# A change to a kernel

A Trainium2 kernel in raw Bass. Each change is traced through the code before it is run; then its result is given, and at the end why.

## The inputs

From the reference program:

~~~python
D_MODEL = 1024
BATCH = 1
SEQ = 512
DEPTH = 2
CHUNK = 64
N_MEM = 256
N_MIXERS = 4
EPS = 1e-6
ROPE_THETA = 10000.0
A_EXPAND = 128
A_HEADS = D_MODEL // A_EXPAND
A_KDIM = A_EXPAND
A_VDIM = D_MODEL // A_HEADS
A_WIDTH = A_HEADS * A_KDIM
B_KERNEL = 31
B_WIDTH = D_MODEL
C_HEAD_DIM = 64
C_Q_HEADS = D_MODEL // C_HEAD_DIM
C_GROUP = 8
C_KV_HEADS = C_Q_HEADS // C_GROUP
C_WINDOW = 128
C_WINDOW_CHUNKS = C_WINDOW // CHUNK
C_Q_WIDTH = C_Q_HEADS * C_HEAD_DIM
C_KV_WIDTH = C_KV_HEADS * C_HEAD_DIM
D_HEAD_DIM = 64
D_HEADS = D_MODEL // D_HEAD_DIM
D_WIDTH = D_HEADS * D_HEAD_DIM
D_QBLOCK = 128
X_HEADS = 4
X_HEAD_DIM = 128
X_WIDTH = X_HEADS * X_HEAD_DIM
MIX_WIDTH = D_MODEL
OUT_IN = MIX_WIDTH + X_WIDTH
A_IN = 4 * A_WIDTH + X_WIDTH
B_IN = 2 * B_WIDTH + X_WIDTH
C_IN = C_Q_WIDTH + 2 * C_KV_WIDTH + X_WIDTH
D_IN = 3 * D_WIDTH + D_HEADS + X_WIDTH
FFN_HIDDEN = -(-8 * D_MODEL // (3 * 256)) * 256
kernel_name = "hybrid_interleaved_streaming_trunk"
~~~

The reference program's inputs, by name, type and shape:

~~~text
x: float32 [1, 512, 1024]
mem: float32 [1, 256, 1024]
positions: int32 [1, 512]
norm_mix_g: float32 [2, 1024]
norm_ffn_g: float32 [2, 1024]
w_out: float32 [2, 1536, 1024]
xattn_w_kv: float32 [2, 1024, 1024]
ffn_w_gu: float32 [2, 1024, 5632]
ffn_w_down: float32 [2, 2816, 1024]
mem_norm_g: float32 [1024]
final_norm_g: float32 [1024]
a_w_in: float32 [1, 1024, 4608]
a_b_in: float32 [1, 4608]
a_lb_table: float32 [3, 1024]
a_onorm_g: float32 [1, 128]
b_w_in: float32 [1, 1024, 2560]
b_b_in: float32 [1, 2560]
b_dw_w: float32 [1, 31, 1024]
b_dw_b: float32 [1, 1024]
b_ln_g: float32 [1, 1024]
b_ln_b: float32 [1, 1024]
c_w_in: float32 [0, 1024, 1792]
c_b_in: float32 [0, 1792]
c_sinks: float32 [0, 16]
d_w_in: float32 [0, 1024, 3600]
d_b_in: float32 [0, 3600]
~~~

## The kernel

This version passes the check below. Parts that the changes do not touch are left out, as marked.

~~~python
from contextlib import ExitStack
import concourse.bass as bass
from concourse import mybir
F32 = mybir.dt.float32
F32R = mybir.dt.float32r
U32 = mybir.dt.uint32
ALU = mybir.AluOpType
ACT = mybir.ActivationFunctionType
AX_X = mybir.AxisListType.X
P = 128
EPS = 1e-6
CHUNK = 1024
def trunk(nc, x, mem, g_mix, g_ffn, w_out, w_kv, w_gu, w_down, g_mem, g_fin,
          a_w, a_b, a_lb, a_on, b_w, b_b, b_dw, b_dwb, b_lng, b_lnb, out):
    S, D = x.shape[1], x.shape[2]
    M = mem.shape[1]
    KT = D // P
    ST = S // P
    MT = M // P
    XH = 4
    XW = XH * P
    NH = D // P
    FH = w_down.shape[1]
    FT = FH // P
    MIXT = KT + XH
    TAPS = b_dw.shape[1]
    PAD = TAPS - 1
    NLB = a_lb.shape[0]
    GT = 4
# ... lines 30 to 37 stand in the diff
        rounds.append([(pos + i, kind, c) for i, (kind, c) in enumerate(kinds)])
        pos += len(kinds)
    MID = KT // 2
    centre = [[]] * 5 + [[0, 1], [2, 3, 4], [5, 6]]
    pe_taps = [4, 3, 3, 3, 7, 8, 8, 8]
    sizes = [("kv0", 2 * XH), ("xq0", XH), ("val", 2 * GT), ("head", 3 * NH),
             ("out0", MIXT), ("gu0", 2 * FT), ("down0", FT),
             ("mix1", pos), ("out1", MIXT), ("gu1", 2 * FT), ("down1", FT)]
    first, NCH = {}, 0
    for name, n in sizes:
        first[name] = NCH
        NCH += n
    tile0, nt = {}, 0
    for name, n in (("kv0", XH), ("xq0", XH), ("head", 3 * NH), ("gu0", 2 * FT),
                    ("mix1", 2 * KT), ("gu1", 2 * FT)):
        tile0[name] = nt
        nt += n
    X_PAIRS = list(range(KT // 2, MIXT // 2))
    M_PAIRS = list(range(KT // 2))
    out_order = [[(g, k) for g in range(2) for k in X_PAIRS + M_PAIRS],
                 [(0, k) for k in X_PAIRS + M_PAIRS] + [(1, k) for k in X_PAIRS + M_PAIRS]]
    vec_rows, col, at = [], {}, 0
    for name, ap in (("mix0", g_mix[0]), ("mix1", g_mix[1]), ("ffn0", g_ffn[0]), ("ffn1", g_ffn[1]),
                     ("mem", g_mem), ("fin", g_fin), ("a_b", a_b[0]), ("lb0", a_lb[0]), ("lb1", a_lb[1]),
                     ("lb2", a_lb[2]), ("a_on", a_on[0])):
# ... lines 63 to 83 left out
    with ExitStack() as ctx:
# ... lines 85 to 94 left out
        def sem(name):
            return ctx.enter_context(nc.semaphore(name))
# ... lines 97 to 111 left out
        rinv = place("rinv", [P, S])
# ... lines 113 to 115 left out
        xgt = place("xgt", [P, 2, S])
        evt = place("evt", [P, 2, S])
        at_kv = where[0]
        KTs = [place("memK0", [P, XH, M])]
        VMs = [place("memV0", [P, MT, XW])]
        KTs.append(place("memK1", [P, XH, M], at=at_kv))
        VMs.append(place("memV1", [P, MT, XW], at=at_kv + 4 * XH * M))
        memN = place("memN", [P, KT, M])
# ... lines 124 to 144 left out
        prob = place("prob", [P, ST, M], at=at_heads + 4 * XH * S)
        probT = place("probT", [P, MT, S], at=at_heads + 4 * XH * S + 4 * ST * M)
        memH = place("memH", [P, KT, M], F32R, at=arena)
        memL = place("memL", [P, KT, M], F32R, at=arena + 4 * KT * M)
        mrow = place("mrow", [P, MT, D], at=arena + 8 * KT * M)
        xrow = place("xrow", [P, ST, D], at=arena + 8 * KT * M + 4 * MT * D)
        vrow = place("vrow", [P, 4, P], at=arena + 8 * KT * M + 4 * MT * D + 4 * ST * D)
# ... lines 152 to 173 left out
        ps = ctx.enter_context(nc.psum_tensor("ps", [P, 8, 512], F32))
# ... lines 175 to 184 left out
        lbc = sem("lbc")
        lbe = sem("lbe")
        x_tr = sem("x_tr")
        kv_done = sem("kv_done")
        x_upd = sem("x_upd")
        xg_ready, xg_hi, xg_lo = sem("xg_ready"), sem("xg_hi"), sem("xg_lo")
        sq_ready, sq_sum = sem("sq_ready"), sem("sq_sum")
        stat_done = sem("stat_done")
        ms_ready = sem("ms_ready")
        r_ready = sem("r_ready")
        xq_ready = sem("xq_ready")
        sc_done, mx_ready, p_exp, p_norm = sem("sc_done"), sem("mx_ready"), sem("p_exp"), sem("p_norm")
        p_inv = sem("p_inv")
        pt_done, pt_ready, xo_done, xo_hi, xo_lo = (sem("pt_done"), sem("pt_ready"), sem("xo_done"),
                                                    sem("xo_hi"), sem("xo_lo"))
        v_done = sem("v_done")
        hc_ready = sem("hc_ready")
        h_act = sem("h_act")
        k_ready = sem("k_ready")
        lv_ready, lv_done, lv_taken = sem("lv_ready"), sem("lv_done"), sem("lv_taken")
        t_ready = sem("t_ready")
        o_done, o_sq, o_stat, o_ms, o_inv = sem("o_done"), sem("o_sq"), sem("o_stat"), sem("o_ms"), sem("o_inv")
        o_step = sem("o_step")
        mix_lo = sem("mix_lo")
        mix_hi = sem("mix_hi")
        silu_ready = sem("silu_ready")
        act_step, act_lo = sem("act_step"), sem("act_lo")
# ... lines 212 to 218 stand in the diff
        c_mu, c_var, c_less = sem("c_mu"), sem("c_var"), sem("c_less")
        c_act, c_norm = sem("c_act"), sem("c_norm")
        f_y, f_tr, f_row, f_row2, s_out = sem("f_y"), sem("f_tr"), sem("f_row"), sem("f_row2"), sem("s_out")
        block = ctx.enter_context(nc.Block())
        HEADS_LOOP = (NH - 2) // 2
        def square_slot(k):
            return (sq if k % 4 < 2 else xgt)[:, k % 2, :]
        def tap_bank(r):
            return 7 if r == KT - 1 else 2 + r % 2
        def at_chunk(base, i=0, k=0):
            return base + i * k, base // 2 + i * (k // 2), base % 2
        @block.sync
        def _(sp):
            def fetch(n, source, shape):
                num, par = n
                if not isinstance(source.offset, int):
                    sp.lower_val(source.offset * 4)
                if not (isinstance(num, int) and num < 2):
                    sp.wait_ge(lo_ready, num - 1)
                sp.dma_start(raw[:, par, :].rearrange("p (k c) -> p k c", c=shape), source).then_inc(landed[par], 16)
            def columns(w, c0):
                return w.rearrange("(k p) c -> p k c", p=P)[:, :, bass.ds(c0, P)]
            def rows(w, k0, c0):
                return w.rearrange("(k p) c -> p k c", p=P)[:, bass.ds(k0, 2), c0:c0 + 512]
# ... lines 243 to 253 left out
            for layer in range(2):
                if layer == 0:
# ... lines 256 to 262 left out
                    with sp.Fori(0, NH // 2) as i:
                        for h in range(2):
                            for j, kind in enumerate((1, 0, 3)):
                                c = 3 * h + j
                                fetch((n + c + i * 6, c % 2), columns(a_w[0], kind * D + h * P + i * (2 * P)), P)
                else:
                    for r in range(KT):
                        for pos, kind, c in rounds[r]:
                            n = first["mix1"] + pos
                            if kind == "V":
                                fetch((n, n % 2), rows(w_kv[1], 2 * c, XW), 512)
                            elif kind == "K":
                                fetch((n, n % 2), columns(w_kv[1], c * P), P)
                            else:
                                fetch((n, n % 2), columns(b_w[0], {"gate": D, "value": 0, "q": 2 * D}[kind] + c * P), P)
# ... lines 278 to 300 left out
        def _(pool):
# ... lines 302 to 328 left out
            def lo(base, i=0, k=0):
                num, half, par = at_chunk(base, i, k)
                pool.wait_ge(hi_ready, num + 1)
# ... lines 332 to 368 left out
            def diagonals(r):
# ... lines 370 to 372 left out
                for dg, weights, at in ((dgH, cst, col["dw"]), (dgL, dwl, 0)):
                    w = weights[:, at:at + TAPS * KT].rearrange("p (t k) -> p t k", k=KT)[:, TAPS - n:, r:r + 1]
                    ins = nc.gpsimd.tensor_tensor(dg[:, r % 2, 0:n, :], ident[:, :].unsqueeze(1).broadcast_to([P, n, P]),
                                                  w.broadcast_to([P, n, P]), ALU.mult)
                ins.then_inc(c_diag, 1)
            diagonals(0)
            for r in range(KT):
                for pos, kind, c in rounds[r]:
                    lo(first["mix1"] + pos + 2)
                    if kind == "gate":
# ... lines 383 to 405 left out
        def _(act):
            def hi(base, i=0, k=0):
                num, half, par = at_chunk(base, i, k)
                if isinstance(num, int) and num >= NCH:
                    return
                act.wait_ge(landed[par], half * 16 + 16)
                if not isinstance(num, int) or num >= 2:
                    act.wait_ge(chunk_done, num - 1)
                nc.scalar.activation(wH[:, par, :], raw[:, par, :], ACT.Copy).then_inc(hi_ready, 1)
            def prep(norm, k):
                done = KT * norm + k
                if norm < 4:
                    act.wait_ge(xg_ready, done + 1)
                    nc.scalar.activation(xgH[:, k, :], xgt[:, k % 2, :], ACT.Copy).then_inc(xg_hi, 1)
# ... lines 420 to 428 left out
            def root(norm):
# ... lines 430 to 435 left out
                nc.scalar.activation(rinv[:, :], msq[:, :], ACT.Sqrt).then_inc(r_ready, 1)
            def attn_exp(layer, h):
                a = XH * layer + h
                act.wait_ge(mx_ready, a + 1)
                if a:
                    act.wait_ge(pt_done, a)
                for t in range(ST):
                    ins = nc.scalar.activation(prob[:, t, :], ps[:, 6 + t // 2, (t % 2) * M:(t % 2 + 1) * M], ACT.Exp,
                                               bias=small[:, 80 + t:81 + t], scale=XSCALE,
                                               accum_out=small[:, 84 + t:85 + t])
                ins.then_inc(p_exp, 1)
                if layer:
                    act.wait_ge(p_inv, h + 1)
                    for t in range(ST):
                        ins = nc.scalar.activation(prob[:, t, :], prob[:, t, :], ACT.Copy, scale=small[:, 92 + t:93 + t])
                    ins.then_inc(p_norm, 1)
            def attn_pt(layer, h):
# ... lines 453 to 456 left out
                nc.scalar.activation(probT[:, :, :], ps[:, 4:6, :], ACT.Copy).then_inc(pt_ready, 1)
            def attn_out(layer, h):
                a = XH * layer + h
                act.wait_ge(xo_done, a + 1)
                nc.scalar.activation(mixH[:, KT + h, :], ps[:, 4, :], ACT.Copy).then_inc(xo_hi, 1)
# ... lines 462 to 471 left out
            for k in range(KT):
                act.wait_ge(m_g, k + 1)
                nc.scalar.activation(memH[:, k, :], memN[:, k, :], ACT.Copy).then_inc(m_hi, 1)
# ... lines 475 to 479 left out
            for layer in range(2):
                if layer == 0:
# ... lines 482 to 490 left out
                    for h in range(XH):
                        attn_exp(0, h)
# ... lines 493 to 495 left out
                        attn_out(0, h)
                    def head_out(h):
                        act.wait_ge(o_done, h + 1)
                        nc.scalar.activation(osq[:, :], ps[:, 4, :], ACT.Square).then_inc(o_sq, 1)
                        act.wait_ge(o_ms, h + 1)
                        nc.scalar.activation(oinv[:, :], oinv[:, :], ACT.Sqrt).then_inc(o_inv, 1)
                    def head(b, i=0, k=0):
                        h, q = b + i * k, b % 2
                        if b >= 2:
                            head_out(h - 2)
                        for j, (func, dst, c) in enumerate(((ACT.Sigmoid, fb, 1), (ACT.Silu, qb, 0), (ACT.Silu, gb, 3))):
                            hi(first["head"] + 3 * b + j + 2, i, 3 * k)
                            if b >= 2 and j == 0:
                                act.wait_ge(lv_taken, (h - 1) * LV)
                            if b >= 2 and j == 2:
                                act.wait_ge(mix_lo, h - 1)
                            if j == 0:
                                act.wait_ge(hc_ready, h + 1)
                            act.wait_ge(tile_free, tile0["head"] + 3 * h + j + 1)
                            nc.scalar.activation(dst[:, q, :], evt[:, (b + j) % 2, :], func,
                                                 bias=hc[:, q, c:c + 1]).then_inc(h_act, 1)
                    head(0)
                    head(1)
                    with act.Fori(0, HEADS_LOOP) as i:
                        head(2, i, 2)
# ... lines 521 to 527 stand in the diff
                        act.wait_ge(c_cent, k + 1)
                        if k >= 4:
                            act.wait_ge(c_sqs, max(k - 4, 1))
                        nc.scalar.activation(square_slot(k), y[:, k, :], ACT.Square).then_inc(c_sq, 1)
                    for r in range(KT):
                        for pos, kind, c in rounds[r]:
# ... lines 534 to 543 stand in the diff
                            if kind == "value":
                                if r == 0:
                                    root(2)
                                act.wait_ge(tile_free, tile0["mix1"] + 2 * r + 1)
                                if r:
# ... lines 549 to 562 stand in the diff
                                for k in centre[r]:
                                    square(k)
                n = first[f"out{layer}"]
                NG = MIXT // 2
                for c in range(2 * NG):
                    if layer == 0 and c == 0:
                        head_out(NH - 2)
                    if layer == 0 and c == 3:
                        head_out(NH - 1)
                    hi(n + c + 2)
                    if layer == 1 and c == 0:
                        attn_pt(1, XH - 1)
                        square(KT - 1)
                        attn_out(1, XH - 1)
                    if layer == 1 and c == 1:
                        act.wait_ge(c_norm, 1)
                        nc.scalar.activation(rsd[:, :], msq[:, :], ACT.Sqrt).then_inc(c_act, 1)
                    if layer == 1 and 1 <= c <= 3:
                        for k in {1: range(0, 6), 2: range(6, 8), 3: range(0)}[c]:
                            act.wait_ge(c_norm, k + 2)
                            if k >= 2:
                                act.wait_ge(mix_lo, NH + k - 1)
                            nc.scalar.activation(evt[:, k % 2, :], xgt[:, k % 2, :], ACT.Silu,
                                                 scale=cst[:, col["lng"] + k:col["lng"] + k + 1],
                                                 bias=cst[:, col["lnb"] + k:col["lnb"] + k + 1]).then_inc(c_act, 1)
                            act.wait_ge(c_act, k + 2)
                            nc.scalar.activation(mixH[:, k, :], evt[:, k % 2, :], ACT.Copy).then_inc(mix_hi, 1)
                    for k in {NG - 1: (0, 1), NG: (2, 3), 2 * NG - 1: range(GT, KT)}.get(c, ()):
                        prep(2 * layer + 1, k)
                def ffn(b, i):
# ... lines 593 to 599 left out
                    nc.scalar.activation(xgt[:, 0, :], evt[:, 0, :], ACT.Silu).then_inc(silu_ready, 1)
# ... lines 601 to 623 left out
                if layer == 0:
                    for m in range(0, KT, KT // 2):
                        nc.scalar.activation(memH[:, m:m + KT // 2, :], memN[:, m:m + KT // 2, :],
                                             ACT.Copy).then_inc(m_hi, KT // 2)
            root(4)
            act.wait_ge(r_ready, 5)
            for t in range(ST):
                act.wait_ge(f_tr, KT)
                nc.scalar.activation(orow[:, t, GT * P:].rearrange("p (k c) -> p k c", c=P), ps[:, GT:KT, t * P:(t + 1) * P],
                                     ACT.Copy, scale=small[:, 68 + t:69 + t]).then_inc(f_row2, 1)
        @block.vector
        def _(dve):
# ... lines 636 to 641 left out
            def lo(base, i=0, k=0):
                num, half, par = at_chunk(base, i, k)
                if isinstance(num, int) and num >= NCH:
                    return
                dve.wait_ge(hi_ready, num + 1)
                V.tensor_tensor(wL[:, par, :], raw[:, par, :], wH[:, par, :].bitcast(F32),
                                ALU.subtract).then_inc(lo_ready, 1)
            def gain(norm, k):
                done = KT * norm + k
                if norm == 4:
                    dve.wait_ge(x_upd, done + 1)
                    V.tensor_scalar(yT[:, k, :], xT[:, k, :], cst[:, col["fin"] + k:col["fin"] + k + 1], None,
                                    ALU.mult).then_inc(f_y, 1)
# ... lines 655 to 660 left out
                V.tensor_scalar(xgt[:, k % 2, :], xT[:, k, :], cst[:, col[name] + k:col[name] + k + 1], None,
                                ALU.mult).then_inc(xg_ready, 1)
            def gain_lo(norm, k):
# ... lines 664 to 666 left out
                V.tensor_tensor(xgL[:, k, :], xgt[:, k % 2, :], xgH[:, k, :].bitcast(F32),
# ... lines 668 to 675 left out
            def mean_square(norm):
                dve.wait_ge(stat_done, norm + 1)
                if norm in (0, 4):
                    link(V.tensor_scalar(small[:, 64:64 + ST], ps[:, 7 if norm else 3, 0:ST], 1.0 / D, EPS, ALU.mult, ALU.add))
# ... lines 680 to 683 left out
                link(V.tensor_scalar(msq[:, :], ps[:, 4 if norm == 2 else 2, :], 1.0 / D, EPS, ALU.mult, ALU.add))
                V.reciprocal(msq[:, :], msq[:, :]).then_inc(ms_ready, 1)
            def scaled(par):
                return V.tensor_tensor(evt[:, par, :], ps[:, par, :], rinv[:, :], ALU.mult)
            def attn_max(layer, h):
                a = XH * layer + h
                dve.wait_ge(sc_done, a + 1)
                link(V.reduce_max(small[:, 88:88 + ST], ps[:, 6:8, :].rearrange("p b (t m) -> p (b t) m", m=M), AX_X))
                V.tensor_scalar(small[:, 80:80 + ST], small[:, 88:88 + ST], -XSCALE, None,
                                ALU.mult).then_inc(mx_ready, 1)
            def attn_norm(layer, h):
# ... lines 695 to 700 left out
                V.tensor_tensor(prob[:, :, :], prob[:, :, :],
                                small[:, 92:92 + ST].unsqueeze(2).broadcast_to([P, ST, M]),
                                ALU.mult).then_inc(p_norm, 1)
            def attn_lo(layer, h):
                a = XH * layer + h
                dve.wait_ge(xo_hi, a + 1)
                V.tensor_tensor(mixL[:, KT + h, :], ps[:, 4, :], mixH[:, KT + h, :].bitcast(F32),
                                ALU.subtract).then_inc(xo_lo, 1)
            dve.wait_ge(m_ss, MT)
            link(V.tensor_scalar(small[:, 2:2 + MT], small[:, 0:MT], 1.0 / D, EPS, ALU.mult, ALU.add))
# ... lines 711 to 714 left out
            for t in range(MT):
                V.tensor_scalar(mrow[:, t, :], mrow[:, t, :], small[:, 4 + t:5 + t], None, ALU.mult).then_inc(m_row, 1)
# ... lines 717 to 719 left out
            for k in range(KT):
                dve.wait_ge(m_tr, k + 1)
                V.tensor_scalar(memN[:, k, :], ps[:, 4 + k % 4, 0:M], cst[:, col["mem"] + k:col["mem"] + k + 1],
                                None, ALU.mult).then_inc(m_g, 1)
# ... lines 724 to 737 left out
            link(V.tensor_tensor(headc[:, 4, :], shifted[:, 0, :], top, ALU.mult))
            link(V.tensor_scalar(headc[:, 5, :], headc[:, 4, :], -1.0, 1.0, ALU.mult, ALU.add))
# ... lines 740 to 742 left out
            for c in range(2 * XH):
# ... lines 744 to 746 left out
                if c < XH:
                    V.tensor_copy(KTs[0][:, c, :], ps[:, c % 2, 0:M]).then_inc(tile_free, 1)
# ... lines 749 to 754 left out
            for layer in range(2):
                if layer == 0:
# ... lines 757 to 768 left out
                    for h in range(XH):
# ... lines 770 to 774 left out
                        if c % GT == GT - 1:
                            dve.wait_ge(chunk_done, n + c + 1)
                            for t in range(ST):
                                V.scalar_tensor_tensor(out=val[:, t, 512 * (c // GT):512 * (c // GT + 1)], in0=ps[:, t, :],
                                                       scalar=small[:, 68 + t:69 + t],
                                                       in1=vbias[:, 512 * (c // GT):512 * (c // GT + 1)],
                                                       op0=ALU.mult, op1=ALU.add).then_inc(v_done, 1)
                        attn_lo(0, h)
# ... lines 783 to 785 left out
                    def level(lv, h, q):
# ... lines 787 to 792 left out
                        if lv == 0:
                            V.tensor_tensor(A, A, fb[:, q, :], ALU.mult).then_inc(lv_ready, 1)
                        elif lv <= 8:
# ... lines 796 to 800 left out
                            V.tensor_tensor(Ao, Ao, T[:, :, 0:1].broadcast_to([P, nb, L]), ALU.mult)
                            ins = V.tensor_tensor(Be, Be, T[:, :, 1:2].broadcast_to([P, nb, L]), ALU.mult)
                            if lv <= 7:
                                ins = V.tensor_tensor(sums(lv), T[:, :, 0], T[:, :, 1], ALU.mult)
                            ins.then_inc(lv_ready, 1)
                        bank = ps[:, 6 + lv % 2, :]
                        if lv < MASKED:
                            V.copy_predicated(att_view(0, ST * P + P, ST), mask[:, lv, :].bitcast(U32).unsqueeze(1).broadcast_to([P, ST, P]),
                                              bank.rearrange("p (b t) -> p b t", t=P)).then_inc(lv_taken, 1)
                        elif lv == MASKED:
                            V.tensor_copy(att_view(P, 2 * (S + P), 2), bank[:, 0:2 * P].rearrange("p (b t) -> p b t", t=P)).then_inc(lv_taken, 1)
                        else:
                            V.tensor_copy(att[:, 0:2, 2 * P:4 * P], bank.rearrange("p (b t) -> p b t", t=2 * P)).then_inc(lv_taken, 1)
                    def att_view(offset, step, count):
                        return bass.AP(tensor=att[:, :, :].tensor, offset=offset, ap=[[ST * S, P], [step, count], [1, P]])
                    def out_ms(h):
                        dve.wait_ge(o_stat, h + 1)
                        V.tensor_scalar(oinv[:, :], ps[:, 5, :], 1.0 / P, EPS, ALU.mult, ALU.add).then_inc(o_step, 1)
                        dve.wait_ge(o_step, 4 * h + 1)
                        V.reciprocal(oinv[:, :], oinv[:, :]).then_inc(o_ms, 1)
                    def out_split(h, q):
                        dve.wait_ge(o_inv, h + 1)
                        V.tensor_tensor(mixt[:, :], ps[:, 4, :], oinv[:, :], ALU.mult).then_inc(o_step, 1)
                        dve.wait_ge(o_step, 4 * h + 2)
                        V.scalar_tensor_tensor(out=mixt[:, :], in0=mixt[:, :], scalar=cst[:, col["a_on"]:col["a_on"] + 1],
                                               in1=gb[:, q, :], op0=ALU.mult, op1=ALU.mult).then_inc(o_step, 1)
                        dve.wait_ge(o_step, 4 * h + 3)
                        V.tensor_scalar(mixH[:, bass.ds(h, 1), :], mixt[:, :].unsqueeze(1), 1.0, None, ALU.mult).then_inc(o_step, 1)
# ... lines 829 to 831 left out
                    def head(b, i=0, k=0):
# ... lines 833 to 835 left out
                        V.tensor_scalar(hc[:, q, :].unsqueeze(2), headc[:, :, bass.ds(h, 1)], 1.0, None, ALU.mult).then_inc(hc_ready, 1)
# ... lines 837 to 854 left out
                        V.tensor_scalar(vh[:, q, :, :], val[:, :, bass.ds(h * P, P)], 1.0, None, ALU.mult).then_inc(k_ready, 1)
                    def forget(h, q):
                        dve.wait_ge(hc_ready, h + 1)
                        dve.wait_ge(h_act, 3 * h + 1)
                        V.tensor_scalar(fb[:, q, :], fb[:, q, :], hc[:, q, 5:6], hc[:, q, 4:5], ALU.mult, ALU.add).then_inc(t_ready, 1)
                        dve.wait_ge(t_ready, h + 1)
                        V.tensor_scalar(kb[:, q, :], fb[:, q, :], -1.0, 1.0, ALU.mult, ALU.add)
# ... lines 862 to 866 left out
                else:
                    tapped = [0]
                    def taps(r, t0, t1):
                        for t in range(t0, t1):
                            w = cst[:, col["dw"] + t * KT + r:col["dw"] + t * KT + r + 1]
                            u = upad[:, t:t + S]
                            if t == 0:
                                b = col["dwb"] + r
                                ins = V.tensor_scalar(y[:, r, :], u, w, cst[:, b:b + 1], ALU.mult, ALU.add)
                            elif t == 1:
                                ins = V.tensor_scalar(y2[:, :], u, w, None, ALU.mult)
                            else:
                                dve.wait_ge(c_tap, tapped[0] - 1)
                                to = y2[:, :] if t % 2 else y[:, r, :]
                                ins = V.scalar_tensor_tensor(out=to, in0=u, scalar=w, in1=to, op0=ALU.mult, op1=ALU.add)
                            ins.then_inc(c_tap, 1)
                            tapped[0] += 1
                    def add_taps(r):
                        dve.wait_ge(c_tap, tapped[0])
                        dve.wait_ge(c_pe, r + 1)
                        V.tensor_tensor(y[:, r, :], ps[:, tap_bank(r), :], y[:, r, :], ALU.add).then_inc(c_y, 1)
                    mean_square(2)
                    dve.wait_ge(r_ready, 3)
                    dve.wait_ge(silu_ready, FT)
                    dve.wait_ge(s_zero, 2)
                    for r in range(KT):
                        n = first["mix1"] + rounds[r][0][0]
                        last = TAPS - pe_taps[r]
                        if r:
                            dve.wait_ge(c_sig, r)
                            dve.wait_ge(c_u, r)
                        dve.wait_ge(chunk_done, n + 1)
                        scaled(0).then_inc(tile_free, 1)
                        dve.wait_ge(chunk_done, n + 2)
# ... lines 901 to 908 stand in the diff
                            dve.wait_ge(c_ulo, r)
                        b = col["b_b"] + r
# ... lines 911 to 933 stand in the diff
                NG = MIXT // 2
                for c in range(2 * NG):
                    if layer == 0 and c < 3:
                        for lv in range(4 * c, min(4 * c + 4, LV)):
                            level(lv, NH - 1, (NH - 1) % 2)
                            if lv == 0:
                                out_ms(NH - 2)
                            if lv == 2:
                                out_split(NH - 2, NH % 2)
                    if layer == 0 and c == 3:
                        out_ms(NH - 1)
                        out_split(NH - 1, (NH - 1) % 2)
                    if c == 0:
                        dve.wait_ge(lo_ready, n + c + 2)
                    lo(n + c + 2)
                    if layer == 1 and c == 0:
                        add_taps(KT - 1)
                        dve.wait_ge(c_y, KT)
                        dve.wait_ge(c_sum, KT - 2)
                        V.tensor_tensor(ysum[:, :], ysum[:, :], y[:, KT - 1, :], ALU.add).then_inc(c_sum, 1)
                        dve.wait_ge(c_sum, KT - 1)
                        V.tensor_tensor(y[:, KT - 1, :], y[:, KT - 1, :], mid[:, :], ALU.subtract).then_inc(c_cent, 1)
                        dve.wait_ge(c_sq, KT)
                        dve.wait_ge(c_sqs, KT - 2)
                        V.tensor_tensor(sqsum[:, :], sqsum[:, :], square_slot(KT - 1), ALU.add).then_inc(c_sqs, 1)
                        attn_lo(1, XH - 1)
                        dve.wait_ge(c_mu, 1)
                        link(V.scalar_tensor_tensor(out=mu[:, :], in0=ps[:, 6, :], scalar=1.0 / D, in1=mid[:, :],
                                                    op0=ALU.mult, op1=ALU.subtract))
                        link(V.tensor_tensor(msq[:, :], mu[:, :], mu[:, :], ALU.mult))
                        dve.wait_ge(c_var, 1)
                        link(V.scalar_tensor_tensor(out=msq[:, :], in0=ps[:, 7, :], scalar=1.0 / D, in1=msq[:, :],
                                                    op0=ALU.mult, op1=ALU.subtract))
# ... lines 967 to 972 left out
                    if layer == 1 and 1 <= c <= 2:
                        for k in {1: range(0, 6), 2: range(6, 8)}[c]:
# ... lines 975 to 977 left out
                            V.tensor_tensor(xgt[:, k % 2, :], y[:, k, :], rsd[:, :], ALU.mult).then_inc(c_norm, 1)
# ... lines 979 to 992 left out
                def ffn(b, i):
# ... lines 994 to 1012 left out
                    V.tensor_tensor(xgt[:, 1, :], evt[:, 1, :], xgt[:, 0, :], ALU.mult).then_inc(act_step, 1)
                    dve.wait_ge(act_step, 2 * m + 1)
                    V.tensor_scalar(actH[:, bass.ds(j, 1), :], xgt[:, 1, :].unsqueeze(1), 1.0, None, ALU.mult).then_inc(act_step, 1)
                    dve.wait_ge(act_step, 2 * m + 2)
                    V.tensor_tensor(actL[:, bass.ds(j, 1), :], xgt[:, 1, :].unsqueeze(1), actH[:, bass.ds(j, 1), :].bitcast(F32),
# ... lines 1018 to 1042 left out
            for t in range(ST):
                V.tensor_scalar(orow[:, t, 0:GT * P].rearrange("p (k c) -> p k c", c=P), ps[:, 0:GT, t * P:(t + 1) * P],
                                small[:, 68 + t:69 + t], None, ALU.mult).then_inc(f_row, 1)
        @block.tensor
        def _(pe):
# ... lines 1048 to 1052 left out
            def tile_chunk(base, number, i=0, k=0, other=None, width=S, between=None, ready=None, bank=None):
                num, half, par = at_chunk(base, i, k)
                H, L = other or (xgH, xgL)
                if number is not None and (not isinstance(number, int) or number >= 2):
                    pe.wait_ge(tile_free, number - 1)
                bank = par if bank is None else bank
                pe.wait_ge(lo_ready, num + 1)
                for kt in range(KT):
                    if ready is not None:
                        pe.wait_ge(xg_lo, KT * ready + kt + 1)
                    w = slice(kt * P, (kt + 1) * P)
                    ins = exact(ps[:, bank, 0:width], (wH[:, par, w], wL[:, par, w]), (H[:, kt, :], L[:, kt, :]),
                                kt == 0, kt == KT - 1)
                    if kt == KT - 1:
                        ins.then_inc(chunk_done, 1)
                    if between is not None:
                        between(kt)
            def group_chunk(base, bank, acts, start, stop, i=0, k=0, between=None):
                num, half, par = at_chunk(base, i, k)
                pe.wait_ge(lo_ready, num + 1)
                for kk in range(2):
                    right = acts(kk)
                    for t in range(GT):
                        w = slice(kk * 512 + t * P, kk * 512 + (t + 1) * P)
                        ins = exact(ps[:, bank + t, :], (wH[:, par, w], wL[:, par, w]), right,
# ... lines 1078 to 1095 left out
            def attn_scores(layer, h):
                a = XH * layer + h
                pe.wait_ge(xq_ready, a + 1)
                if a:
                    pe.wait_ge(p_norm, a)
                for t in range(ST):
                    ins = mm(ps[:, 6 + t // 2, (t % 2) * M:(t % 2 + 1) * M], xq[:, h, t * P:(t + 1) * P], KTs[layer][:, h, :],
                             start=True, stop=True)
                ins.then_inc(sc_done, 1)
            def attn_turn(layer, h):
                a = XH * layer + h
                pe.wait_ge(p_norm, a + 1)
# ... lines 1108 to 1113 left out
            def attn_values(layer, h):
                a = XH * layer + h
                pe.wait_ge(pt_ready, a + 1)
                for m in range(MT):
                    ins = mm(ps[:, 4, :], VMs[layer][:, m, h * P:(h + 1) * P], probT[:, m, :], start=(m == 0), stop=(m == MT - 1))
                ins.then_inc(xo_done, 1)
# ... lines 1120 to 1144 left out
            def memory_values(num, c):
                pe.wait_ge(lo_ready, num + 1)
                par = num % 2
# ... lines 1148 to 1156 left out
            for c in range(2 * XH):
                if c < XH:
                    tile_chunk(n + c, tile0["kv0"] + c, other=(memH, memL), width=M)
# ... lines 1160 to 1169 left out
            for layer in range(2):
                if layer == 0:
                    n = first["xq0"]
                    for c in range(XH):
                        tile_chunk(n + c, tile0["xq0"] + c, ready=0 if c == 0 else None)
                        if c == 0:
                            stat(0)
                if layer == 0:
# ... lines 1178 to 1181 left out
                    for c in range(2 * GT):
# ... lines 1183 to 1198 left out
                        if c % 2:
                            attn_values(0, c // 2)
                    pe.wait_ge(v_done, 2 * ST)
                    pe.wait_ge(xo_lo, XH)
                    def level(lv, h, q, first_head):
# ... lines 1204 to 1210 left out
                        bank = ps[:, 6 + lv % 2, :]
                        A, B = qb[:, q, :], kb[:, q, :]
                        if lv < MASKED:
                            for b in range(ST):
                                f = slice(b * P, (b + 1) * P)
                                ins = mm(bank[:, f], B[:, f], A[:, f], start=True, stop=True)
                        elif lv == MASKED:
                            for b in range(2):
                                ins = mm(bank[:, b * P:(b + 1) * P], B[:, 2 * b * P:(2 * b + 1) * P],
                                         A[:, (2 * b + 1) * P:(2 * b + 2) * P], start=True, stop=True)
                        else:
                            for b in range(2):
                                ins = mm(bank[:, 2 * b * P:2 * (b + 1) * P], B[:, b * P:(b + 1) * P], A[:, 2 * P:4 * P],
# ... lines 1224 to 1243 left out
                            head_values(h - 1, 1 - b % 2, b == 1)
                    def head(b, i=0, k=0):
                        h = b + i * k
                        for j in range(3):
                            tile_chunk(first["head"] + 3 * b + j, tile0["head"] + 3 * h + j, i, 3 * k,
                                       between=lambda kt: places(4 * j + kt // 2, h, b) if kt % 2 else None)
                    head(0)
                    head(1)
                    with pe.Fori(0, HEADS_LOOP) as i:
                        head(2, i, 2)
                        head(3, i, 2)
                else:
                    pe.wait_ge(tile_free, tile0["mix1"])
                    for r in range(KT):
                        for pos, kind, c in rounds[r]:
                            num = first["mix1"] + pos
                            if kind in ("gate", "value"):
                                bank = int(kind == "value")
                                tile_chunk(num, tile0["mix1"] + 2 * r + bank, bank=bank, ready=2 if num == first["mix1"] else None)
                                if pos == 0:
                                    stat(2)
                                if kind == "gate" and r:
                                    tile_taps(r - 1)
                                if kind == "gate" and r > XH:
# ... lines 1268 to 1290 stand in the diff
                            mm(ps[:, 5, :], ones[:, :], ysum[:, :], start=True, stop=True).then_inc(c_mid_pe, 1)
                    pe.wait_ge(c_y, KT - 1)
                n = first[f"out{layer}"]
                NG = MIXT // 2
                pe.wait_ge(tile_free, tile0[f"gu{layer}"])
                for c, (g, kp) in enumerate(out_order[layer]):
                    if kp >= KT // 2 and (layer, c) != (1, 1):
                        pe.wait_ge(xo_lo, XH * layer + 2 * (kp - KT // 2) + 2)
                    elif kp < KT // 2:
                        pe.wait_ge(mix_lo, NH * layer + 2 * kp + 2)
                    beside = None
                    if layer == 0 and c < 3:
                        beside = lambda p: places(4 * c + p, NH, NH)
# ... lines 1304 to 1317 stand in the diff
                n = first[f"gu{layer}"]
                t0 = tile0[f"gu{layer}"]
                tile_chunk(n, t0, ready=2 * layer + 1)
                stat(2 * layer + 1)
                tile_chunk(n + 1, t0 + 1)
                with pe.Fori(0, FT - 1) as i:
                    tile_chunk(n + 2, t0 + 2 + 2 * i, i, 2)
                    tile_chunk(n + 3, t0 + 3 + 2 * i, i, 2)
                n = first[f"down{layer}"]
                pairs = FT // 2
                def hidden(kp):
                    return lambda kk: (actH[:, kp * 2 + kk, :], actL[:, kp * 2 + kk, :])
                def hidden_at(base, i):
                    return lambda kk: tuple(a[:, bass.ds(i * 4 + base + kk, 1), :].rearrange("p a s -> p (a s)") for a in (actH, actL))
                pe.wait_ge(tile_free, t0 + 2 * FT)
                pe.wait_ge(act_lo, FT * layer + FT - 1)
                group_chunk(n, 0, hidden(0), True, False)
                pe.wait_ge(act_lo, FT * layer + FT)
                group_chunk(n + 1, 0, hidden(1), False, False)
                with pe.Fori(0, (pairs - 3) // 2) as i:
                    group_chunk(n + 2, 0, hidden_at(4, i), False, False, i, 2)
                    group_chunk(n + 3, 0, hidden_at(6, i), False, False, i, 2)
                group_chunk(n + pairs - 1, 0, hidden(pairs - 1), False, True)
                group_chunk(n + pairs, GT, hidden(0), True, False)
# ... lines 1342 to 1359 left out
def kernel(**inputs):
# ... lines 1361 to 1365 left out
    for name in _INS:
        a = np.ascontiguousarray(inputs[name])
        arrays[f"in_{name}"] = a
        args.append(nc.dram_tensor(f"in_{name}", a.shape, mybir.dt.from_np(a.dtype), kind="ExternalInput").ap())
    shape = np.asarray(inputs["x"]).shape
    args.append(nc.dram_tensor("out_0", shape, F32, kind="ExternalOutput").ap())
# ... lines 1372 to 1374 left out
~~~

## The check

Each version is built for the chip and then run in the instruction-level simulator with its race detector on. The run must end, and the outputs must be finite and agree with the reference within bounds. A version can fail by a data race, a semaphore race, a deadlock, NaN or inf, wrong values, a read of memory that it has not written, or a refusal by the build. The simulator fills memory that was never written with NaN and refuses most reads of bytes that still belong to an earlier tile. The race detector takes semaphore waits and drains, with what follows from them, as order. Queue order serves between TensorE's matmuls and transposes, except in the row-tile case below; on another engine it does not order a compute instruction's write after an earlier compute instruction's read, whatever the distance. It also counts as data races, when nothing orders them, two engines on one PSUM bank and 32-partition quadrant, reads included; two matmuls from different row tiles of one tiling mode into one bank and quadrant; and two Pool instructions in which different Q7 cores both read or both write the same 16 partitions, the cores being counted from each operand's start partition. A wait on an engine's compute instruction covers its earlier compute instructions. Most reads of SBUF or PSUM bytes last written under another tensor's name are refused, padding included.

## Change 1, to the kernel above

~~~diff
--- before.py
+++ after.py
@@ -30,8 +30,8 @@
     LV = 10
     MASKED = 8
     XSCALE = float(P) ** -0.5
-    extra = [[("K", 0), ("K", 1), ("K", 2)], [("K", 3), ("q", 0), ("q", 1)], [("V", 0), ("V", 1), ("q", 2)],
-             [("V", 2), ("V", 3), ("q", 3)], [], [], [], []]
+    extra = [[(kv, k), ("q", c), (kv, k + 1)] for kv, k, c in (("K", 0, 0), ("K", 2, 1), ("V", 0, 2), ("V", 2, 3))]
+    extra += [[]] * (KT - XH)
     rounds, pos = [], 0
     for r in range(KT):
         kinds = [("gate", r), ("value", r)] + extra[r]
@@ -212,7 +212,7 @@
         c_sig, c_u, c_uhi, c_ulo, c_tap, c_y = (sem("c_sig"), sem("c_u"), sem("c_uhi"), sem("c_ulo"), sem("c_tap"),
                                                 sem("c_y"))
         c_dw, c_diag, c_pe = sem("c_dw"), sem("c_diag"), sem("c_pe")
-        e_free = sem("e_free")
+        k_free, q_free = sem("k_free"), sem("q_free")
         c_sum = sem("c_sum")
         c_mid_pe, c_mid = sem("c_mid_pe"), sem("c_mid")
         c_cent, c_sq, c_sqs = sem("c_cent"), sem("c_sq"), sem("c_sqs")
@@ -521,7 +521,7 @@
                         head(3, i, 2)
                 else:
                     def query_bias(c):
-                        act.wait_ge(e_free, XH + c + 1)
+                        act.wait_ge(q_free, c + 1)
                         b = col["b_b"] + 2 * KT + c
                         nc.scalar.activation(xq[:, c, :], xgt[:, c % 2, :], ACT.Identity, bias=cst[:, b:b + 1]).then_inc(xq_ready, 1)
                     def square(k):
@@ -534,10 +534,9 @@
                             hi(first["mix1"] + pos + 2)
                             if kind == "gate" and r > XH:
                                 attn_pt(1, r - XH - 1)
-                                attn_out(1, r - XH - 1)
                             if kind == "K":
                                 act.wait_ge(chunk_done, first["mix1"] + pos + 1)
-                                nc.scalar.activation(KTs[1][:, c, :], ps[:, 6 + c % 2, 0:M], ACT.Copy).then_inc(e_free, 1)
+                                nc.scalar.activation(KTs[1][:, c, :], ps[:, 6, 0:M], ACT.Copy).then_inc(k_free, 1)
                             if kind == "V" and c == XH - 1:
                                 act.wait_ge(chunk_done, first["mix1"] + pos + 1)
                                 nc.scalar.activation(VMs[1][:, :, :], ps[:, 4:4 + MT, :], ACT.Copy).then_inc(kv_done, 1)
@@ -549,14 +548,16 @@
                                     act.wait_ge(c_u, r)
                                 b = col["b_b"] + KT + r
                                 nc.scalar.activation(gate[:, :], evt[:, 0, :], ACT.Sigmoid, bias=cst[:, b:b + 1]).then_inc(c_sig, 1)
-                                if 2 <= r < 2 + XH:
-                                    query_bias(r - 2)
-                                if r >= XH:
-                                    attn_exp(1, r - XH)
+                                if 1 <= r <= XH:
+                                    query_bias(r - 1)
                                 act.wait_ge(c_u, r + 1)
                                 if r:
                                     act.wait_ge(c_pe, r)
                                 nc.scalar.activation(upH[:, :], upad[:, :], ACT.Copy).then_inc(c_uhi, 1)
+                                if r > XH:
+                                    attn_out(1, r - XH - 1)
+                                if r >= XH:
+                                    attn_exp(1, r - XH)
                                 if r == XH:
                                     act.wait_ge(c_mid_pe, 1)
                                     nc.scalar.activation(mid[:, :], ps[:, 5, :], ACT.Copy, scale=1.0 / (MID * P)).then_inc(c_mid, 1)
@@ -901,8 +902,6 @@
                         scaled(1).then_inc(tile_free, 1)
                         if r:
                             add_taps(r - 1)
-                        if r > XH:
-                            attn_lo(1, r - XH - 1)
                         dve.wait_ge(c_sig, r + 1)
                         dve.wait_ge(tile_free, tile0["mix1"] + 2 * r + 2)
                         if r:
@@ -911,23 +910,24 @@
                         V.scalar_tensor_tensor(out=upad[:, PAD:PAD + S], in0=evt[:, 1, :], scalar=cst[:, b:b + 1],
                                                in1=gate[:, :], op0=ALU.add, op1=ALU.mult).then_inc(c_u, 1)
                         dve.wait_ge(c_u, r + 1)
-                        taps(r, 0, 2)
+                        taps(r, 0, 4)
                         if r >= XH:
                             attn_max(1, r - XH)
-                        taps(r, 2, last // 2)
+                        taps(r, 4, 8)
+                        if r > XH:
+                            attn_lo(1, r - XH - 1)
                         if r >= XH:
                             attn_norm(1, r - XH)
-                        taps(r, last // 2, last)
+                        taps(r, 8, last)
                         dve.wait_ge(c_tap, tapped[0])
                         V.tensor_tensor(y[:, r, :], y[:, r, :], y2[:, :], ALU.add).then_inc(c_tap, 1)
                         tapped[0] += 1
                         for pos, kind, c in rounds[r]:
                             if kind == "q":
-                                dve.wait_ge(e_free, XH + c)
                                 dve.wait_ge(chunk_done, first["mix1"] + pos + 1)
                                 if c >= 2:
                                     dve.wait_ge(xq_ready, XH + c - 1)
-                                V.tensor_tensor(xgt[:, c % 2, :], ps[:, 6 + c % 2, :], rinv[:, :], ALU.mult).then_inc(e_free, 1)
+                                V.tensor_tensor(xgt[:, c % 2, :], ps[:, 7, :], rinv[:, :], ALU.mult).then_inc(q_free, 1)
                 def less(k):
                     V.tensor_tensor(y[:, k, :], y[:, k, :], mu[:, :], ALU.subtract).then_inc(c_less, 1)
                 n = first[f"out{layer}"]
@@ -1268,23 +1268,24 @@
                                     if r == XH + 1:
                                         pe.wait_ge(c_mid, 1)
                                     attn_turn(1, r - XH - 1)
+                                if kind == "value" and r > XH:
                                     attn_values(1, r - XH - 1)
                             elif kind == "V":
                                 if c == 0:
                                     pe.wait_ge(ms_ready, 3)
                                 memory_values(num, c)
                             else:
-                                e = c if kind == "K" else XH + c
-                                if e >= 2:
-                                    pe.wait_ge(e_free, e - 1)
+                                if c:
+                                    pe.wait_ge(k_free if kind == "K" else q_free, c)
                                 mem_in = (memH, memL) if kind == "K" else None
                                 if kind == "K" and c == 0:
                                     pe.wait_ge(m_lo, 2 * KT)
-                                tile_chunk(num, None, bank=6 + c % 2, other=mem_in, width=M if mem_in else S)
+                                tile_chunk(num, None, bank=6 if mem_in else 7, other=mem_in, width=M if mem_in else S)
                         if r >= XH:
                             if r == XH:
                                 pe.wait_ge(kv_done, 2)
-                                pe.wait_ge(e_free, 2 * XH)
+                                pe.wait_ge(k_free, XH)
+                                pe.wait_ge(q_free, XH)
                             attn_scores(1, r - XH)
                         if r == XH:
                             pe.wait_ge(c_sum, MID - 1)
@@ -1304,14 +1305,15 @@
                     if layer == 0 and c == 3:
                         beside = lambda p: head_stat(NH - 1, False) if p == 0 else None
                     if layer == 1 and c == 1:
+                        pe.wait_ge(p_norm, 2 * XH)
                         tile_taps(KT - 1)
                         attn_turn(1, XH - 1)
-                        attn_values(1, XH - 1)
                         pe.wait_ge(c_sum, KT - 1)
                         mm(ps[:, 6, :], ones[:, :], ysum[:, :], start=True, stop=True).then_inc(c_mu, 1)
                         pe.wait_ge(c_y, KT)
                         pe.wait_ge(c_sqs, KT - 1)
                         mm(ps[:, 7, :], ones[:, :], sqsum[:, :], start=True, stop=True).then_inc(c_var, 1)
+                        attn_values(1, XH - 1)
                         pe.wait_ge(xo_lo, 2 * XH)
                     group_chunk(n + c, GT * g, lambda kk: (mixH[:, 2 * kp + kk, :], mixL[:, 2 * kp + kk, :]),
                                 c % NG == 0, c % NG == NG - 1, between=beside)
~~~

### Trace

1. Hunks in order.
 - `extra`: chunk order of layer 1 becomes K0 q0 K1 | K2 q1 K3 | V0 q2 V1 | V2 q3 V3.
 - Semaphores: `e_free` becomes `k_free` and `q_free`.
 - ACT `query_bias` waits on `q_free`, and runs in rounds 1 to 4 rather than 2 to 5.
 - ACT: `attn_out` leaves the gate step. The K copy reads bank 6. `attn_out` and `attn_exp` now follow the `upH` write.
 - DVE: `attn_lo` moves between taps; tap splits become 4 and 8; the q step reads bank 7 and increments `q_free`.
 - PE: `attn_values` moves behind the value chunk; K uses bank 6, q bank 7; score waits split in two.
 - PE tail at c = 1: a new wait `p_norm, 2 * XH`; `attn_values` goes behind the two mean/variance matmuls.

2. Count of chunks. Each of rounds 0 to 3 still has gate, value and three extras; rounds 4 to 7 have two. The total is 4·5 + 4·2 = 28, as before, so `first["out1"]` holds. SP, Pool, ACT and PE all loop over `rounds`, so they see the same order. V chunks remain 0,1,2,3, with `c == XH - 1` the last, at pos 19. A q matmul between V0 and V1 goes to bank 7, not to banks 4 and 5 that ACT reads for `VMs[1]`, so the V sums keep their bits.

3. Bank 6 for K. Does K1 overwrite K0 while ACT reads it? PE for c = 1 does `pe.wait_ge(k_free ..., c)`, that is 1, and the increment is on the ACT copy of K0. K2 waits for 2, K3 for 3. ACT reaches the K0 copy at pos 2 after `hi(4)`, which needs only chunk pos 2 itself done, so K1 is not awaited before the copy that frees it. Closed, and no cycle.

4. Bank 7 for q. q1 (round 1) waits `q_free` 1, given at the end of DVE's round 0, which waits only for q0's chunk. q2 waits 2, q3 waits 3. The old K1 also wrote bank 7 in round 0 unguarded; the reason that this holds is that the first gate waits all `xg_lo` of norm 2, values computed from the finished residual. `k_free` has only ACT increments and `q_free` only DVE ones, so each value has one meaning and no wait can be met by another engine's increment.

5. q0 now writes `xgt[:, 0, :]` in round 0, a round earlier. Could a reader of that slot still run? The readers are ACT's `xgH` copy and DVE's `gain_lo` of norm 2. PE waits `xg_lo` for all eight tiles in the first gate, and DVE has waited `chunk_done` since; `gain_lo` itself reads `xgH`. Both readers are ordered, including DVE's own earlier read. `rinv` is covered by `dve.wait_ge(r_ready, 3)`.

6. Reuse of `xgt` by q2 and q3. DVE waits `xq_ready` XH + c − 1: 5 for q2, 6 for q3. Those are `query_bias(0)` and `query_bias(1)`, in ACT rounds 1 and 2. `query_bias(0)` waits `q_free` 1, from DVE's round 0. `query_bias(3)` runs in round 4 with `q_free` 4 from round 3. Every wait looks back a round, so these cannot lock. The later square that uses `xgt[:, 0, :]` in round 6 (k = 2) follows the scores that consumed `xq[:, 2, :]`, through `sc_done` and `mx_ready`.

7. Scores into banks 6 and 7, round 4: PE waits `kv_done` 2, `k_free` 4, `q_free` 4, then `xq_ready` 5 and `p_norm` 4. All readers of both banks have finished. For heads 1 to 3, `p_norm` a stands on ACT after its exp, and exp waited for `mx_ready` after DVE's maximum. Closed.

8. Round 5 by hand.
 - PE: gate, `tile_taps(4)`, `c_mid` 1, `attn_turn(1, 0)` after `p_norm` 5 into banks 4 and 5; then the value chunk, then `attn_values(1, 0)` after `pt_ready` 5; then `attn_scores(1, 1)`.
 - ACT: gate step `attn_pt(1, 0)`; value step sigmoid, `upH`, `attn_out(1, 0)` after `xo_done` 5, `attn_exp(1, 1)` after `mx_ready` 6.
 - DVE: taps 0 to 4, `attn_max` after `sc_done` 6, taps to 8, `attn_lo` after `xo_hi` 5, `attn_norm`.
 Is there a cycle? `attn_out` needs PE's values only; `attn_exp` needs `attn_max`, which precedes `attn_lo`; `attn_lo` needs `attn_out`, which precedes `attn_exp`. `upH` needs `c_pe` 5, from `tile_taps(4)` in this round's gate. The chain runs forward. The value chunk's weights were split in round 4, so PE does not need ACT's round 5 first.

9. Bank 4 in round 6: `attn_turn(1, 1)` writes it after DVE's `attn_lo(1, 0)` read. Some lines of `attn_turn` are left out, but the printed wait `p_norm` 6 suffices: ACT gives it after `p_inv` 6, which DVE gives in `attn_norm`, behind `attn_lo` in program order, and a wait covers earlier instructions. ACT's own read in `attn_out` precedes too. The PSUM rule of the Trainium skill, one engine at a time per bank and quadrant, is kept.

10. `small` and `prob`. ACT rewrites `prob` for head h only after `pt_done` a. DVE overwrites the reciprocals only after the next exp, which follows ACT's scaling by the earlier ones. ACT's accumulated sums are overwritten after `mx_ready` of the next head, behind `attn_norm`. Closed.

11. Does moving `upH` before exp open bank 7? `tile_taps(7)` writes bank 7, where head 3's scores lie, and `c_uhi` 8 no longer implies that exp has read them. The added `pe.wait_ge(p_norm, 2 * XH)` stands before `tile_taps(KT - 1)`: 8 comes after exp of head 3. For r below 7 `tap_bank` is 2 or 3. Closed by that line.

12. Tail at c = 1. PE: taps 7, turn 3, wait `c_sum` 7, matmul to bank 6, wait `c_y` 8 and `c_sqs` 7, matmul to bank 7, then values 3. ACT at c = 0: `attn_pt`, `square(7)`, `attn_out`. DVE: `add_taps(7)`, sums, centring, `sqsum` giving `c_sqs` 7, then `attn_lo` waiting `xo_hi` 8. `square(7)` precedes `attn_out` and `sqsum` precedes `attn_lo`, so PE's waits are met before anything needs values 3. `xo_lo` 8 then frees the chunk. Chunk c = 0 needs `xo_lo` 6, from DVE's round 6. No lock.

13. Tap splits: `last` is 31 minus pe_taps, 23 to 28, so ranges 0–4, 4–8, 8–last cover each tap once in order, and the `c_tap` waits use the running count.

14. No printed line yields a fault. The riskiest new access is PE's `tile_taps(7)` on bank 7 beside ACT's exp read, closed by `pe.wait_ge(p_norm, 2 * XH)`; next is PE's turn onto bank 4 after `attn_lo`, closed through `p_inv` and `p_norm`. The forecast is that the version runs to its end with right values; what remains is risk in the lines left out of Pool and of the attention helpers.

Verdict before the run: it passes the check (chance of passing: 87 in 100).

### Result

The version passed the check.

## Why change 1 passed

A near version failed with a data race:

~~~text
PsumBankConflict: PSUM bank conflict (core 0): PE WRITE(ps) and the earlier DVE READ(ps) both use PSUM bank 7, partitions 0-31, and nothing orders them: the earlier instruction is DVE instruction #976 and engine PE is only synchronized with DVE instructions through #971.
Prior Instruction I-3401 : DVE TensorReduce wait:S[sc_done]>=8 out=[dt.float32@small_55_set+88:[[128, 128], [1, 4]]] in=[dt.float32@ps_set+3072:[[4096, 128], [256, 4], [1, 256]]] op=AluOpType.max axis=AxisListType.X  update:S[lbc]++1
[cut]
~~~

From that version to this one:

~~~diff
--- before.py
+++ after.py
@@ -1306,4 +1306,5 @@
                         beside = lambda p: head_stat(NH - 1, False) if p == 0 else None
                     if layer == 1 and c == 1:
+                        pe.wait_ge(p_norm, 2 * XH)
                         tile_taps(KT - 1)
                         attn_turn(1, XH - 1)
~~~

The weakest place is bank 7 at the output step of layer 1. `tap_bank(r)` returns 7 for `KT - 1`, and head 3's scores lie in banks 6 and 7, read by DVE in `attn_max` and by ACT in `attn_exp`.

In the kernel before the change, ACT ran `attn_exp(1, r - XH)` ahead of the copy into `upH`. `attn_exp` waits for `mx_ready`, so `c_uhi` 8 stood behind both reads. That `tile_taps` waits on `c_uhi` is likely; its body is left out. The change puts the copy first, and `c_uhi` 8 then says nothing about the scores.

The added `pe.wait_ge(p_norm, 2 * XH)` restores the order. ACT gives `p_norm` 8 after head 3's exp, and that exp waited for `mx_ready` 8, which DVE gives after its maximum.

The near version lacks only this line. Its message names the earlier read: I-3401, a `TensorReduce` waiting `sc_done` >= 8, reading `ps_set+3072` onward, which is banks 6 and 7, so `attn_max(1, 3)`. The PE write is not named in the uncut part; it is likely `tile_taps(KT - 1)`, the first bank 7 write after the missing wait. The deciding rule, that two engines on one bank and quadrant must be ordered, is in the message and in the Trainium skill's PSUM page.

On a chip. No chip run of this version is shown, and a pass in the simulator leaves that open.

The trace in hindsight. The forecast was right. Step 11 decided it: it saw that `c_uhi` 8 lost its meaning and closed bank 7 with the added wait. It spoke of ACT's exp read; the near run reports DVE's maximum on the same bank, and the same line covers both.

Step 9 is false in "ACT gives it after `p_inv` 6": the line is `act.wait_ge(p_inv, h + 1)`, which for head 1 waits for 2. The order it argued still stands, since `attn_lo(1, 0)` precedes `attn_norm(1, 1)` on DVE.

Step 9's claim that `attn_norm` gives `p_inv`, step 10's account of the reciprocals and step 11's use of `c_uhi` rest on left-out lines. The pass settles the doubt that step 14 kept about those lines, for the simulator only.

To carry over. When a copy is moved ahead of a PSUM reader on the same engine, check every later writer of that bank that relied on the copy's semaphore to cover the reader, and the other engine's read that the reader had waited for.
